# A change to a kernel

A Trainium2 kernel in raw Bass. Each change is traced through the code before it is run; then its result is given, and at the end why.

## The inputs

From the reference program:

~~~python
D_MODEL = 1024
BATCH = 1
SEQ = 512
DEPTH = 1
D_MIX = D_MODEL
D_REC = D_MIX // 2
D_ATT = D_MIX - D_REC
N_LRU_BLOCKS = 8
LRU_BLOCK = D_REC // N_LRU_BLOCKS
LRU_C = 8.0
CONV_WIDTH = 4
HEAD_DIM = 64
N_HEADS = D_ATT // HEAD_DIM
DILATED_PATTERNS = ((128, 1), (512, 4), (2048, 16))
ROPE_THETA = 10000.0
NORM_EPS = 1e-6
NEG_INF = -1e30
D_IN_PROJ = 2 * D_REC + 4 * D_ATT
SPLIT_IDX = (D_REC, 2 * D_REC, 2 * D_REC + D_ATT, 2 * D_REC + 2 * D_ATT, 2 * D_REC + 3 * D_ATT)
DEPTH_2 = 2
GRID_W = 64
CTX_LEN = 256
Q_BLOCK = 128
EPS = 1e-6
N_MOD = 6
A_HEADS = D_MODEL // 256
A_VDIM = 2 * HEAD_DIM
B_HEADS = D_MODEL // 128
B_KV_HEADS = B_HEADS // 4
B_GROUP = B_HEADS // B_KV_HEADS
A_Q = A_HEADS * 2 * HEAD_DIM
A_K = A_HEADS * 2 * HEAD_DIM
A_V = A_HEADS * A_VDIM
B_Q = B_HEADS * HEAD_DIM
B_K = B_KV_HEADS * HEAD_DIM
B_V = B_KV_HEADS * HEAD_DIM
EVEN_SPLITS = [A_Q, A_Q + A_K, A_Q + A_K + A_V, A_Q + A_K + A_V + B_Q, A_Q + A_K + A_V + B_Q + B_K]
MLA_NOPE = 64
def setup_inputs(seed=0):
    out = dict(first_inputs(seed))
    for name, value in second_inputs(seed + 1).items():
        if name != "x":
            out[name + "_2"] = value
    return out
def setup_inputs(seed=0):
    import zlib
    import numpy as np
    out = dict(_drawn_inputs(seed))
    spreads = {}
    factors = {'conv_b': 4.05,
     'b_rg_a': 8.0,
     'b_rg_x': 8.0,
     'b_ada_2': 4.578,
     'norm_mix_2': 3.808,
     'a_qk_norm_2': 6.244,
     'diff_lambda_2': 4.528,
     'a_subln_2': 2.972,
     'b_qk_norm_2': 8.0,
     'mla_q_norm_2': 8.0,
     'mla_kv_norm_2': 5.1,
     'mla_qk_norm_2': 8.0}
    for name, (base, spread) in spreads.items():
        noise = np.random.default_rng([zlib.crc32(name.encode()), seed]).standard_normal(out[name].shape)
        drawn = base * np.exp(spread * noise) if base else spread * noise
        out[name] = __import__('jax').numpy.asarray(drawn.astype(out[name].dtype))
    for name, factor in factors.items():
        out[name] = (out[name] * factor).astype(out[name].dtype)
    return out
~~~

## The kernel

This version passes the check below. Parts that the changes do not touch are left out, as marked.

~~~python
from contextlib import ExitStack
import numpy as np
import concourse.bass as bass
from concourse import mybir
ALU = mybir.AluOpType
ACT = mybir.ActivationFunctionType
F32 = mybir.dt.float32
FR = mybir.dt.float32r
I32 = mybir.dt.int32
U32 = mybir.dt.uint32
AX = mybir.AxisListType.X
D = 1024
# ... lines 13 to 35 left out
def constants():
    ident = np.eye(128, dtype=np.float32)
# ... lines 38 to 55 left out
        both = np.stack([c_, s_], 1).astype(np.float32)
        return both.reshape(4, 128, 2 * dim).transpose(1, 0, 2).reshape(128, 8 * dim)
    return {"k_ident": ident, "k_mask": mask.astype(np.float32), "k_sel": sel.reshape(128, 384), "k_inv": inv,
# ... lines 59 to 62 left out
        self.sems, self.n, self.found, self.bank = {}, {}, {}, {}
# ... lines 64 to 82 left out
    def read(self, *label):
        return self.c.sem(f"read{self.c.bank[label][0]}"), 1
    def bank_of(self, label):
        return self.c.bank[label][0]
    def wait_ge(self, name, *key):
        if name == "read":
            b, v = self.c.bank[key]
            name = f"read{b}"
        elif name == "full":
            name = f"full{self.c.bank[key][0]}"
            v = self.c.value(name, key)
        else:
            v = self.c.value(name, key)
        if self.seen.get(name, 0) < v:
            self.e.wait_ge(self.c.sem(name), v)
            self.seen[name] = v
# ... lines 99 to 101 left out
    def fill(self, b, *label):
        n = self.n.get(b, 0)
        if n and self.e.seen.get(f"read{b}", 0) < n:
            self.e.e.wait_ge(self.c.sem(f"read{b}"), n)
            self.e.seen[f"read{b}"] = n
        self.n[b] = n + 1
        self.c.bank[label] = (b, n + 1)
        return b
    def full(self, *label):
        return self.e.up(f"full{self.c.bank[label][0]}", *label)
def program(nc, T, out, known):
    ctx = ExitStack()
    with ctx:
        C = Counts(nc, ctx, known)
        v, s, g, pe, sp = nc.vector, nc.scalar, nc.gpsimd, nc.tensor, nc.sync
        V, S, G, P, Q = (Engine("V", v, C), Engine("S", s, C), Engine("G", g, C), Engine("P", pe, C),
                         Engine("Q", sp, C))
        K = Banks(P, C)
# ... lines 120 to 122 left out
        ctx.enter_context(nc.sbuf_tensor("gap0", [128, 15280], F32))
        RQ = ctx.enter_context(nc.sbuf_tensor("RQ", [128, 512], FR))
        ctx.enter_context(nc.sbuf_tensor("gap2", [128, 336], F32))
        RK = []
        for j in range(6):
            ctx.enter_context(nc.sbuf_tensor(f"gapk{j}", [128, 512], F32))
            RK.append(ctx.enter_context(nc.sbuf_tensor(f"RK{j}", [128, 512], FR)))
        PS = ctx.enter_context(nc.psum_tensor("PS", [128, 8, 512], F32))
        psf = PS[:].rearrange("p b n -> p (b n)")
        def bank(b):
            return PS[:, b, :]
# ... lines 134 to 147 left out
        M = Region(52, 11)
# ... lines 149 to 166 left out
        ident, sel, mask, inv = M.take(128), M.take(384), M.take(512), M.take(32)
# ... lines 168 to 349 left out
        def pe_ada_end(l, j, b, b2=None):
# ... lines 351 to 359 left out
            else:
                for hf, b_ in enumerate((b, b2)):
                    K.fill(b_, "adat", l, j, hf)
                    for k in range(4 * hf, 4 * hf + 4):
                        m = pe.transpose(bank(b_)[:, 128 * (k % 4):128 * (k % 4) + 128],
                                         row_mem(l, j)[:, perm(k) if j > 2 else slice(128 * k, 128 * k + 128)], ident)
# ... lines 366 to 476 left out
        def pe_hT(tag, behind=None, chunks=(0, 8)):
            n = chunks[0] * len(HTP[tag])
            xn_wait(P, tag)
            for c in range(*chunks):
                for pi, (j0, nj, m_) in enumerate(HTP[tag]):
                    b = K.fill(((4, 5, 2, 3) if tag in ("m0", "m1") else (4, 5, 6, 7))[n % 4], "hT", tag, c, pi)
                    n += 1
                    for j in range(nj):
                        m = pe.transpose(bank(b)[:, 128 * j:128 * j + 128],
                                         XN6[:, j0 + j, perm(c) if tag in ("m0", "m1") else
                                             slice(128 * c, 128 * c + 128)], ident)
                    m.then_inc(*K.full("hT", tag, c, pi))
                if behind:
                    behind(c)
# ... lines 491 to 493 left out
            e.wait_ge("mod", l, j1, 0 if l < 0 else 1)
        def hT_of(tag):
            return HT4 if tag == "n1" else HT6
        def dve_hT(tag):
            sh, sc = MC[NORM[tag][5][0]], MG[NORM[tag][5][1]]
            mod_wait(V, tag)
            n = 0
            for c in range(8):
                for pi, (j0, nj, m_) in enumerate(HTP[tag]):
                    n += 1
                    if n % 2:
                        V.wait_ge("full", "hT", tag, c, pi)
                        v.tensor_scalar(hT_of(tag)[:, c, 128 * j0:128 * (j0 + nj)],
                                        bank(V.bank_of(("hT", tag, c, pi)))[:, 0:128 * nj], sc[:, c, m_:m_ + 1],
                                        sh[:, c, m_:m_ + 1], ALU.mult, ALU.add).then_inc(*V.read("hT", tag, c, pi))
        def act_hT(tag):
            sh, sc = MC[NORM[tag][5][0]], MG[NORM[tag][5][1]]
            mod_wait(S, tag)
            n = 0
            for c in range(8):
                for pi, (j0, nj, m_) in enumerate(HTP[tag]):
                    n += 1
                    if n % 2 == 0:
                        S.wait_ge("full", "hT", tag, c, pi)
                        s.activation(hT_of(tag)[:, c, 128 * j0:128 * (j0 + nj)],
                                     bank(S.bank_of(("hT", tag, c, pi)))[:, 0:128 * nj], ACT.Identity,
                                     bias=sh[:, c, m_:m_ + 1], scale=sc[:, c, m_:m_ + 1])\
                            .then_inc(*S.read("hT", tag, c, pi))
        qp_use = [[], []]
        class Attn:
            def __init__(self, tag, units, Pb, Pt, masked=False, fill=(), fills=None, Rb=None):
                self.tag, self.units, self.Pb, self.Pt, self.masked = tag, units, Pb, Pt, masked
                self.Rb = Rb
                self.mx, self.den, self.rd = st(16), st(8), st(8)
                self.mixed = bool(units[-1].get("mix"))
                n = len(units)
                rest, self.fill = list(fill), []
                for i in range(n):
                    k = -(-len(rest) // (n - i))
                    self.fill.append(rest[:k])
                    rest = rest[k:]
                if fills is not None:
                    self.fill = [fills.get(i, []) for i in range(n)]
                for i, u in enumerate(units):
                    r_ = u.get("row")
                    if r_ is not None:
                        uses = qp_use[r_]
                        u["cell"] = QP[r_][len(uses) % 2]
                        n_ = 256 * r_ + 128 * (len(uses) % 2)
                        u["cellr"] = RQ[:, n_:n_ + 128]
                        u["cell_before"] = uses[-2] if len(uses) >= 2 else None
                        uses.append((tag, i))
        def pool_attn(A):
            for i, u in enumerate(A.units):
                r_ = u["row"]
                if u["cell_before"]:
                    G.wait_ge("full", "sc", *u["cell_before"])
                u["ready"](G)
                G.wait_ge("qz", 0)
                g.tensor_copy(u["cell"][64 * r_:64 * r_ + 64, :], u["q"]).then_inc(*G.up("qp", A.tag, i))
        def pe_scores(A, i):
            u = A.units[i]
            p0, nk = 2 * (i % 2), u["nk"]
            K.fill(p0, "sc", A.tag, i)
            if nk > 512:
                K.fill(p0 + 1, "sc2", A.tag, i)
                K.n[p0 + 1] -= 1
            u["ready"](P)
            if u.get("row") is not None:
                P.wait_ge("qp", A.tag, i)
            q = u["cell"] if u.get("row") is not None else u["q"]
            if u.get("khl"):
                at = 0
                for n0, n1, *parts in u["khl"]:
                    for n_, kk_ in enumerate(parts):
                        m = pe.matmul(PS[:, p0 + at // 512, 0:n1 - n0], u["cellr"], kk_[:, n0:n1], start=(n_ == 0),
                                      stop=(n_ == 1))
                    at += n1 - n0
            else:
                for a in range(0, nk, 512):
# ... lines 574 to 592 stand in the diff
            for step in range(n + 4):
                if step < n:
                    pe_scores(A, step)
                i = step - 2
                if 0 <= i < n and not A.units[i].get("skip"):
                    pe_turn_p(A, i)
                i = step - 3
                if 0 <= i < n and not A.units[i].get("skip"):
                    u = A.units[i]
                    nn = u["nk"] // 128
                    b = K.fill(6 + (i // 2 if A.mixed else i) % 2, "pv", A.tag, i)
                    P.wait_ge("read", "tr", A.tag, i)
                    u["vready"](P)
                    ptc = A.Pt[i % len(A.Pt)]
                    for k in range(nn):
                        m = pe.matmul(bank(b)[:, 0:128], ptc[:, 128 * k:128 * k + 128], u["v"](k), start=(k == 0),
                                      stop=(k == nn - 1))
                    m.then_inc(*K.full("pv", A.tag, i))
                i = step - 4
                if 0 <= i < n:
                    for it in A.fill[i]:
                        fill(it)
        def act_exp(A, i):
            u = A.units[i]
            nk, p0 = u["nk"], 2 * (i % 2)
            pc = A.Pb[i % len(A.Pb)]
            if i >= 4:
                if A.units[i - 4].get("skip"):
                    S.wait_ge("mix2", A.tag, i - 3)
                else:
                    S.wait_ge("full", "tr", A.tag, i - 4)
            if i >= 8:
                S.wait_ge("rd", A.tag, i - 8 + (i % 2 == 0 and A.Rb is not None))
            S.wait_ge("mx", A.tag, i)
            ex = s.activation(pc[:, 0:nk], pc[:, 0:nk] if A.masked else psf[:, 512 * p0:512 * p0 + nk], ACT.Exp,
                              bias=A.mx[:, i % 8:i % 8 + 1], accum_out=A.den[:, i % 8:i % 8 + 1])
            ex.then_inc(*(S.up("exp", A.tag, i) if A.masked else S.read("sc", A.tag, i)))
        def act_attn(A, fill=None):
            n = len(A.units)
            for step in range(n + 4):
                i = step - 1
                if A.mixed and 0 <= i < n and A.units[i].get("mix"):
                    pc = A.Pb[i % len(A.Pb)]
                    S.wait_ge("mixr", A.tag, i)
                    S.wait_ge("read", "sc", A.tag, i)
                    s.activation(pc[:, 0:A.units[i]["nk"]], pc[:, 0:A.units[i]["nk"]], ACT.Copy,
                                 scale=A.rd[:, i % 8:i % 8 + 1]).then_inc(*S.up("mixs", A.tag, i))
                if step < n:
                    act_exp(A, step)
                i = step - 2
                if 0 <= i < n and i % 2 == 0 and not A.units[i].get("skip"):
                    nk = A.units[i]["nk"]
                    if i >= len(A.Pt):
                        S.wait_ge("full", "pv", A.tag, i - len(A.Pt))
                    S.wait_ge("full", "tr", A.tag, i)
                    s.copy(A.Pt[i % len(A.Pt)][:, 0:nk], psf[:, 2048:2048 + nk]).then_inc(*S.read("tr", A.tag, i))
                i = step - 4
                if 0 <= i < n:
                    for it in A.fill[i]:
                        fill(it)
        def dve_max(A, i):
            u = A.units[i]
            nk, p0 = u["nk"], 2 * (i % 2)
            nm = A.mx[:, i % 8:i % 8 + 1]
            sc_ = psf[:, 512 * p0:512 * p0 + nk]
            V.wait_ge("full", "sc", A.tag, i)
            if i >= 8:
                V.wait_ge("exp", A.tag, i - 8) if A.masked else V.wait_ge("read", "sc", A.tag, i - 8)
            if A.masked:
                if i >= 4:
                    V.wait_ge("full", "tr", A.tag, i - 4)
                v.tensor_tensor_reduce(out=A.Pb[i % len(A.Pb)][:, 0:nk], in0=sc_, in1=mask[:, u["moff"]:u["moff"] + nk],
                                       scale=1.0, scalar=-3e38, op0=ALU.add, op1=ALU.max, accum_out=nm)\
                    .then_inc(*V.read("sc", A.tag, i))
                V.wait_ge("read", "sc", A.tag, i)
                v.tensor_scalar(nm, nm, -1.0, None, ALU.mult).then_inc(*V.up("mx", A.tag, i))
            else:
                v.tensor_reduce(nm, sc_, AX, ALU.max, negate=True).then_inc(*V.up("mx", A.tag, i))
        def dve_mid(A, i):
            rd = A.rd[:, i % 8:i % 8 + 1]
# ... lines 673 to 678 left out
        def dve_attn(A, fill=None):
            n = len(A.units)
            for step in range(n + 4):
# ... lines 682 to 687 left out
                if odd:
                    nk = A.units[i]["nk"]
                    pc, p_ = A.Pb[i % len(A.Pb)], A.Pb[(i - 1) % len(A.Pb)]
                    V.wait_ge("mixs", A.tag, i)
                    v.scalar_tensor_tensor(pc[:, 0:nk], p_[:, 0:nk], A.rd[:, (i - 1) % 8:(i - 1) % 8 + 1], pc[:, 0:nk],
# ... lines 693 to 696 left out
                if 0 <= i < n and i % 2 and not A.units[i].get("skip"):
                    nk = A.units[i]["nk"]
                    k = i - (len(A.Pt) if not A.mixed else 2 * len(A.Pt))
                    if not A.mixed and i >= len(A.Pt):
                        V.wait_ge("full", "pv", A.tag, i - len(A.Pt))
                    if A.mixed and i >= 2:
                        V.wait_ge("full", "pv", A.tag, i - 2)
                    V.wait_ge("full", "tr", A.tag, i)
                    v.tensor_copy(A.Pt[i % len(A.Pt)][:, 0:nk], psf[:, 2048:2048 + nk])\
                        .then_inc(*V.read("tr", A.tag, i))
                i = step - 3
                if 0 <= i < n and not A.units[i].get("skip"):
                    u = A.units[i]
                    b, vo, dv = V.bank_of(("pv", A.tag, i)), u.get("vo", 0), u["dv"]
                    V.wait_ge("full", "pv", A.tag, i)
                    if A.mixed:
                        v.tensor_copy(u["out"], bank(b)[:, vo:vo + dv]).then_inc(*V.read("pv", A.tag, i))
                    else:
                        V.wait_ge("rd", A.tag, i)
                        v.tensor_scalar(u["out"], bank(b)[:, vo:vo + dv], A.rd[:, i % 8:i % 8 + 1], None, ALU.mult)\
                            .then_inc(*V.read("pv", A.tag, i))
                i = step - 4
                if 0 <= i < n:
                    for it in A.fill[i]:
                        fill(it)
        def pool_pairs(A, fill=None):
            n = len(A.units)
            for step in range(n + 4):
                if step < n and A.units[step].get("row") is not None:
                    u = A.units[step]
                    r_ = u["row"]
                    if u["cell_before"]:
                        G.wait_ge("full", "sc", *u["cell_before"])
                    u["ready"](G)
                    G.wait_ge("qz", 0)
                    if step >= 4 and step % 2 == 0:
                        G.wait_ge("rb", A.tag, step - 3)
                    own, other = u["cellr"][64 * r_:64 * r_ + 64, :], u["cellr"][64 - 64 * r_:128 - 64 * r_, :]
                    g.tensor_copy(own, u["q"]).then_inc(*G.up("qh", A.tag, step))
                    G.wait_ge("qh", A.tag, step)
                    g.tensor_tensor(other, u["q"], own.bitcast(F32), ALU.subtract).then_inc(*G.up("qp", A.tag, step))
                i = step - 2
                if i % 2 and 0 <= i < n:
                    if A.units[i].get("row") is not None:
                        G.wait_ge("qp", A.tag, min(step, n - 1))
                    G.wait_ge("rd", A.tag, i)
                    if i >= 4:
                        G.wait_ge("full", "tr", A.tag, i - 4)
                    g.tensor_copy(A.Rb[i // 2 % 2].rearrange("p (r f) -> p r f", r=2),
                                  A.rd[:, (i - 1) % 8:(i - 1) % 8 + 2].unsqueeze(2).broadcast_to([128, 2, 64]))\
                        .then_inc(*G.up("rb", A.tag, i))
                i = step - 4
                if 0 <= i < n:
                    for it in A.fill[i]:
                        fill(it)
        def pe_pairs(A, fill=None):
            n = len(A.units)
            for step in range(n + 4):
                if step < n:
                    pe_scores(A, step)
                i = step - 4
                if 0 <= i < n:
                    for it in A.fill[i]:
                        fill(it)
                i = step - 2
                if 0 <= i < n:
                    if i % 2:
                        P.wait_ge("rb", A.tag, i)
                    pe_turn_p(A, i, A.Rb[i // 2 % 2] if i % 2 else None)
                i = step - 3
                if i % 2 and 0 <= i < n:
                    nn = A.units[i]["nk"] // 128
                    b = K.fill(6, "pv", A.tag, i)
                    P.wait_ge("read", "tr", A.tag, i)
                    A.units[i]["vready"](P)
                    for k in range(nn):
                        for r_ in range(2):
                            u = A.units[i - 1 + r_]
                            ptc = A.Pt[(i - 1 + r_) % len(A.Pt)]
                            m = pe.matmul(bank(b)[64 * r_:64 * r_ + 64, 0:128], u["v"](k),
                                          ptc[:, 128 * k:128 * k + 128], start=(k == 0), stop=(k == nn - 1),
                                          tile_position=(0, 64 * r_))
                    m.then_inc(*K.full("pv", A.tag, i))
        def pt_free(e, A, i):
            k = i - len(A.Pt)
            if k >= 0:
                e.wait_ge("read" if k % 2 else "full", "pv", A.tag, k + 1 - k % 2)
        def act_pairs(A, fill=None):
            n = len(A.units)
            for step in range(n + 4):
                i = step - 4
                if 0 <= i < n:
                    for it in A.fill[i]:
                        fill(it)
                i = step - 2
                if i % 2 and 0 <= i < n:
# ... lines 793 to 799 stand in the diff
            n = len(A.units)
            for step in range(n + 4):
                if step < n:
                    dve_max(A, step)
                i = step - 1
                if i % 2 and 0 <= i < n:
                    a = (i - 1) % 8
                    V.wait_ge("read", "sc", A.tag, i - 1)
                    V.wait_ge("read", "sc", A.tag, i)
                    if i >= 8:
                        V.wait_ge("rb", A.tag, i - 8)
                    v.reciprocal(A.rd[:, a:a + 2], A.den[:, a:a + 2]).then_inc(*V.up("rd", A.tag, i))
                i = step - 4
                if 0 <= i < n:
                    for it in A.fill[i]:
                        fill(it)
                i = step - 2
                if i % 2 == 0 and 0 <= i < n:
                    nk = A.units[i]["nk"]
                    pt_free(V, A, i)
                    V.wait_ge("full", "tr", A.tag, i)
                    v.tensor_copy(A.Pt[i % len(A.Pt)][:, 0:nk], psf[:, 2048:2048 + nk])\
                        .then_inc(*V.read("tr", A.tag, i))
                i = step - 3
                if i % 2 and 0 <= i < n:
                    b = V.bank_of(("pv", A.tag, i))
                    nk = A.units[i]["nk"]
                    V.wait_ge("read", "tr", A.tag, i)
                    V.wait_ge("full", "pv", A.tag, i)
                    v.tensor_tensor(A.units[i]["out"], bank(b)[:, 0:128], A.Pt[i % len(A.Pt)][:, nk:nk + 128], ALU.mult)\
                        .then_inc(*V.read("pv", A.tag, i))
        OUTP = {"oute": 6, "outo": 4}
        def ot_parts(key):
            return [(c, j0, nj) for c in range(4) for (j0, nj) in ((0, 4), (4, 2))] if key == "oute" else []
        def pe_outproj(key, O, OT):
            nts = OUTP[key]
            for k, (c, j0, nj) in enumerate(ot_parts(key)):
                b = K.fill(4 + k % 2, "ot", key, k)
                for j in range(nj):
                    m = pe.transpose(bank(b)[:, 128 * j:128 * j + 128], O[:, j0 + j, 128 * c:128 * c + 128], ident)
                m.then_inc(*K.full("ot", key, k))
            n = 0
            k = len(ot_parts(key))
            if k:
                P.wait_ge("read", "ot", key, k - 1)
                P.wait_ge("read", "ot", key, k - 2)
            for h in range(2):
                weight_wait(P, (key, h))
                w = weight((key, h))
                for j in range(nts):
                    b = K.fill(n % 4, key, h, j)
                    n += 1
                    for c in range(8):
                        m = pe.matmul(bank(b), OT[:, c, 128 * j:128 * j + 128], w[:, c, :], start=(c == 0),
                                      stop=(c == 7))
                    m.then_inc(*K.full(key, h, j))
        def act_outproj(key, OT, scale_blk):
            for k, (c, j0, nj) in enumerate(ot_parts(key)):
                if k % 2 == 0:
                    S.wait_ge("full", "ot", key, k)
                    src = bank(S.bank_of(("ot", key, k)))[:, 0:128 * nj]
                    dst = OT[:, c, 128 * j0:128 * (j0 + nj)]
                    if scale_blk is not None and c < 4:
                        s.activation(dst, src, ACT.Copy, scale=scale_blk).then_inc(*S.read("ot", key, k))
                    else:
                        s.copy(dst, src).then_inc(*S.read("ot", key, k))
        def dve_outproj(key, OT, scale_blk, tmps, l):
            nts = OUTP[key]
            for k, (c, j0, nj) in enumerate(ot_parts(key)):
                if k % 2:
                    V.wait_ge("full", "ot", key, k)
                    src = bank(V.bank_of(("ot", key, k)))[:, 0:128 * nj]
                    dst = OT[:, c, 128 * j0:128 * (j0 + nj)]
                    if scale_blk is not None and c < 4:
                        v.tensor_scalar(dst, src, scale_blk, None, ALU.mult).then_inc(*V.read("ot", key, k))
                    else:
                        v.tensor_copy(dst, src).then_inc(*V.read("ot", key, k))
            for gi, si, np_ in ada_groups(l, 2):
                V.wait_ge("read", "adab", l, 2, gi, 1)
            n = 0
# ... lines 880 to 909 left out
        def sp_loads_c():
            sp.dma_start(ident, T["k_ident"]).then_inc(*Q.up("dc", "x", by=16))
# ... lines 912 to 949 left out
        def pe_colc():
            P.wait_ge("dc", "x")
            K.fill(7, "colc")
            pe.transpose(bank(7)[:, 0:24], rowsc, ident[0:24, 0:24]).then_inc(*K.full("colc"))
        def pe_cols():
            P.wait_ge("d0", "x")
            K.fill(7, "col")
            pe.transpose(bank(7)[:, 0:NROWS - 24], rows, ident[0:NROWS - 24, 0:NROWS - 24]).then_inc(*K.full("col"))
# ... lines 958 to 960 left out
        def pe_bcols():
            P.wait_ge("d2", "x")
            K.fill(5, "bcol")
            pe.transpose(bank(5)[:, 0:48], brows, ident[0:48, 0:48]).then_inc(*K.full("bcol"))
            K.fill(4, "pcol")
            for k in range(8):
                m = pe.transpose(bank(4)[:, 6 * k:6 * k + 6], prows[:, perm(k)], ident[0:6, 0:6])
# ... lines 968 to 1007 left out
        def pe_pos():
            P.wait_ge("pos", 0)
            K.fill(6, "pos")
            pe.transpose(bank(6)[:, 0:4], pos_f, ident[0:4, 0:4]).then_inc(*K.full("pos"))
# ... lines 1012 to 1066 left out
        def act_win_cols(n, dst):
            S.wait_ge("full", "ada", -1, 1, 1)
            for c in range(4):
                S.wait_ge("full", "win", n, c)
                s.copy(dst[:, c, :], bank(S.bank_of(("win", n, c)))).then_inc(*S.read("win", n, c))
# ... lines 1072 to 1196 left out
        def pe_qk_turn(n, j):
            b = K.fill(6 + j % 2, "qk", n, j)
            P.wait_ge("rope", n, j)
            for c in range(4):
                m = pe.transpose(bank(b)[:, 128 * c:128 * c + 128], stg[j % 2][:, 128 * c:128 * c + 128], ident)
# ... lines 1202 to 1224 left out
        def act_win_rows():
            for n in range(2, 6):
                for j in range(4):
# ... lines 1228 to 1232 left out
                    if n >= 4:
                        S.wait_ge("full", "win", n, j)
                        s.copy((vv if n == 4 else gb)[:, j, :], bank(S.bank_of(("win", n, j))))\
# ... lines 1236 to 1248 left out
        def dve_s16():
            v.tensor_tensor(S16, ident[:, 0:16], ident[:, 32:48], ALU.add).then_inc(*V.up("s16"))
            for k in (64, 96):
                V.wait_ge("s16")
                v.tensor_tensor(S16, S16, ident[:, k:k + 16], ALU.add).then_inc(*V.up("s16", k))
        def pool_wr(l):
            if l == 0:
                G.wait_ge("full", "sc", "eb", 46)
# ... lines 1257 to 1275 left out
        for h in range(8):
            for j in range(4):
                r0, c = 64 * (h % 2), h // 2
                units.append(dict(q=qT[r0:r0 + 64, c, 128 * j:128 * j + 128], k=kT[:, c, :], row=h % 2, vo=r0,
                                  nk=128 * (j + 1), moff=384 - 128 * j, dv=64, ready=qk_ready, vready=vv_ready,
# ... lines 1281 to 1341 left out
        def dve_yb():
            V.wait_ge("sgb", 3)
            for i in (30, 31):
                V.wait_ge("read", "pv", "a1", i)
# ... lines 1346 to 1366 left out
        def pe_ybT():
            P.wait_ge("yb", "n", 3)
            for c in range(4):
                b = K.fill(4 + c % 2, "ybT", c)
                for j in range(4):
                    m = pe.transpose(bank(b)[:, 128 * j:128 * j + 128], OO[:, j, 128 * c:128 * c + 128], ident)
# ... lines 1373 to 1474 left out
        behind = [(1, 4), (1, 5)]
        for ij in [(i, j) for i in (0, 1) for j in range(4)] + [(i, j) for i in (2, 3, 4) for j in range(6)]:
            EVEN.append(("mm", *ij))
            if len(behind) > (0 if ij[0] == 2 else 1):
                EVEN.append(("ht", *behind.pop(0)))
            if ij[0] != 2:
                EVEN.append(("hn", *ij))
                behind.append(ij)
        EVEN += [("ht", *ij) for ij in behind]
# ... lines 1484 to 1488 left out
        def pe_even():
            nb_ = 0
            for kind, *ij in EVEN:
# ... lines 1492 to 1505 left out
                elif kind == "ht":
# ... lines 1507 to 1510 left out
                    for k in range(4 if i < 4 else 2):
                        m = pe.transpose(bank(b)[:, 128 * k:128 * k + 128], U_[:, 128 * k:128 * k + 128], ident)
                    m.then_inc(*K.full("hturn", i, j))
        def act_even():
            S.wait_ge("full", "mixb", 3, 1)
            for kind, *ij in EVEN:
                if kind == "hT":
                    act_hT("ne")
                elif kind == "mm":
                    i, j = ij
                    if i == 2:
                        S.wait_ge("full", "even", i, j)
                        s.copy(VV[:, j, 0:512], bank(S.bank_of(("even", i, j)))).then_inc(*S.read("even", i, j))
                    if i == 4:
                        S.wait_ge("full", "even", i, j)
                        s.copy(VV[:, j, 512:640], bank(S.bank_of(("even", i, j)))[:, 128:256])\
# ... lines 1527 to 1537 left out
                elif kind == "ht":
# ... lines 1539 to 1541 left out
                    s.copy(QK[:, blk:blk + nb_, 128 * j:128 * j + 128],
# ... lines 1543 to 1595 left out
        for j in range(6):
            k0, nk = (0, 768) if j < 4 else (512, 256)
            for h in range(4):
                for c in range(2):
                    units.append(dict(q=QK[64 * c:64 * c + 64, h, 128 * j:128 * j + 128], k=QK[:, 4 + h, k0:k0 + nk],
                                      row=c, nk=nk, dv=128, ready=QK_ready, vready=VV_ready,
# ... lines 1602 to 1608 left out
        def act_khl(i):
# ... lines 1610 to 1612 left out
            for n, (n0, n1, a, src) in enumerate(khl(kv, 0, r)):
                s.copy(a, src).then_inc(*S.up("kh", kv, r, n))
# ... lines 1615 to 1621 left out
        for j in range(6):
            k0, nk = (0, 768) if j < 4 else (512, 256)
            for h in range(8):
# ... lines 1625 to 1630 left out
                units.append(dict(q=QK[64 * r:64 * r + 64, 8 + h // 2, 128 * j:128 * j + 128],
                                  khl=hl if j < 4 else hl[1:], row=r, nk=nk, ready=kready, vready=VV_ready,
                                  v=lambda k, h=h, k0=k0: VV[:, k0 // 128 + k, 512 + 64 * (h // 4):576 + 64 * (h // 4)],
                                  out=OT[:, 4 + h // 2, 128 * j:128 * j + 128]))
        ATB = Attn("eb", units, Pb4, [AR[:, H0 + 3072:H0 + 4096], GB[0], GB[3]], Rb=RbA,
# ... lines 1636 to 1641 left out
        def act_fillB(it):
            if it[0] == "sq":
                j = it[1]
                S.wait_ge("read", "pv", "ea", 45)
                S.wait_ge("read", "pv", "ea", 47)
# ... lines 1647 to 1670 left out
        def pe_oute():
            P.wait_ge("subo", 5)
            P.wait_ge("read", "pv", "eb", 47)
# ... lines 1674 to 1703 left out
        def pe_topk(l):
# ... lines 1705 to 1715 left out
            for j in range(4):
                m = pe.transpose(bank(7)[0:16, 128 * j:128 * j + 128], aff[:, j, :], ident)
            m.then_inc(*K.full("tk", l, 0))
            if nts == 6:
                K.fill(6, "tk", l, 1)
                for j in range(2):
                    m = pe.transpose(bank(6)[0:16, 128 * j:128 * j + 128], aff[:, 4 + j, :], ident)
                m.then_inc(*K.full("tk", l, 1))
        def pe_idx(l):
            K.fill(7, "ix", l, 0)
            P.wait_ge("topk", l)
            pe.transpose(bank(7)[0:64, 0:16], idxf[0:16, :], ident[0:16, 0:16])
            pe.transpose(bank(7)[0:64, 16:32], vals[0:16, :], ident[0:16, 0:16]).then_inc(*K.full("ix", l, 0))
            if l == 0:
                K.fill(6, "ix", l, 1)
                pe.transpose(bank(6)[0:32, 32:48], idxf[32:48, 0:32], ident[32:48, 32:48])
                pe.transpose(bank(6)[0:32, 48:64], vals[32:48, 0:32], ident[32:48, 32:48])\
# ... lines 1733 to 1814 left out
        def pe_experts0():
            xs, _ = moe_mem(0)
            turns = [0]
            def turn_x(e):
                P.wait_ge(f"gath{e % 3}", 0, e)
                for hf in range(2):
                    turns[0] += 1
                    b = K.fill(6 + turns[0] % 2, "tx", 0, e, hf)
                    for k in range(4):
                        m = pe.transpose(bank(b)[:, 96 * k:96 * k + 96], xs[e % 3][:, perm(4 * hf + k)],
                                         ident[0:96, 0:96])
                    m.then_inc(*K.full("tx", 0, e, hf))
            def turn_a(e):
# ... lines 1828 to 1830 left out
                for c in range(4):
                    o_ = 256 * (c // 2) + c % 2
                    m = pe.transpose(bank(b)[:, 128 * c:128 * c + 128], acL[e % 2][:, o_:o_ + 255:2], ident)
# ... lines 1834 to 1837 left out
                for c in range(2):
                    m = pe.transpose(bank(b)[:, 128 * c:128 * c + 128], acC[e % 2][:, c::2], ident)
# ... lines 1840 to 1890 left out
        def act_experts0():
            for kind, e, h in moe_order():
# ... lines 1893 to 1899 left out
                if kind == "turn_a":
# ... lines 1901 to 1903 left out
                    s.copy(aL0[e % 2], bank(S.bank_of(("ta", 0, e))).rearrange("p (k c) -> p k c", c=128))\
                        .then_inc(*S.read("ta", 0, e))
                    S.wait_ge("full", "tc", 0, e)
                    s.copy(aC0[e % 2], bank(S.bank_of(("tc", 0, e)))[:, 0:256].rearrange("p (k c) -> p k c", c=128))\
# ... lines 1908 to 1966 left out
        def pe_experts1():
            xs, _ = moe_mem(1)
            nb_ = 0
            for kind, e, h in moe_order():
                if kind == "turn_x":
# ... lines 1972 to 1974 left out
                    for k in range(8):
                        m = pe.transpose(bank(b)[:, 64 * k:64 * k + 64], xs[e % 3][:, perm(k)], ident[0:64, 0:64])
                    m.then_inc(*K.full("tx", 1, e))
                elif kind == "turn_a":
# ... lines 1979 to 1981 left out
                    for c in range(4):
                        m = pe.transpose(bank(b)[:, 128 * c:128 * c + 128], ac1[e % 2][:, c::4], ident)
# ... lines 1984 to 2007 left out
        def act_experts1():
            for kind, e, h in moe_order():
# ... lines 2010 to 2015 left out
                if kind == "turn_a":
# ... lines 2017 to 2019 left out
                    s.copy(aF1[e % 2], bank(S.bank_of(("ta", 1, e))).rearrange("p (k c) -> p k c", c=128))\
# ... lines 2021 to 2195 left out
        def pe_xT(j):
            P.wait_ge(f"xr{j}", 0)
            for hf in range(2):
                b = K.fill(4 + hf, "xT", j, hf)
                for k in range(4):
                    m = pe.transpose(bank(b)[:, 128 * k:128 * k + 128],
                                     XALL[:, j, 512 * hf + 128 * k:512 * hf + 128 * k + 128], ident)
# ... lines 2203 to 2232 left out
        def pe_odd():
# ... lines 2234 to 2246 left out
            for kind, *a in ODD:
# ... lines 2248 to 2259 left out
                elif kind == "C":
# ... lines 2261 to 2263 left out
                    for c in range(0 if j < 4 else 2, 3):
                        m = pe.transpose(bank(b)[:, 128 * c:128 * c + 128], raw[:, j, 128 * c:128 * c + 128], ident)
# ... lines 2266 to 2391 left out
        def grp_free(e, gi):
            if gi >= 2:
                e.wait_ge("full", "pv", "o", 16 * (gi - 2) + 15)
        def pe_up(gi, i):
            if 0 <= i - LAG[gi] < 10:
# ... lines 2397 to 2402 left out
                for h in range(4):
                    m = pe.transpose(bank(b)[0:96, 128 * h:128 * h + 128], U_[:, 96 * h:96 * h + 96], ident)
# ... lines 2405 to 2422 left out
        def act_up(gi, i):
            if 0 <= i - LAG[gi] < 10:
# ... lines 2425 to 2428 left out
                s.copy(GRP[gi % 2][0 if isq else 1][:, :, 128 * j:128 * j + 128],
                       bank(S.bank_of(("ut", gi, k)))[0:96, :].rearrange("p (h t) -> p h t", h=4)).then_inc(*S.read("ut", gi, k))
            if i < 10:
# ... lines 2432 to 2436 left out
                if isq:
                    s.copy(A_[:, 0:384], up_[:, 0:384]).then_inc(*S.up("upA", gi, i))
                    s.activation(U_, up_[:, 0:384], ACT.Square).then_inc(*S.read("up", gi, i))
                else:
                    s.copy(A_, up_).then_inc(*S.up("upA", gi, i))
# ... lines 2442 to 2532 left out
        for gi in range(4):
# ... lines 2534 to 2538 left out
            for hp in range(2):
                for j in range(4):
                    for hh in (2 * hp, 2 * hp + 1):
                        units.append(dict(q=qTg[:, hh, 128 * j:128 * j + 128], k=kTg[:, hh, :], nk=768, ready=ready,
# ... lines 2543 to 2549 left out
        def tensor():
# ... lines 2551 to 2578 left out
            P.wait_ge("read", "pv", "o", 63)
            pe_outproj("outo", None, OT4)
            pe_moe(1)
        def vector():
# ... lines 2583 to 2612 left out
            V.wait_ge("full", "pv", "ea", 47)
# ... lines 2614 to 2622 left out
        def scalar():
# ... lines 2624 to 2649 left out
            S.wait_ge("full", "pv", "ea", 47)
# ... lines 2651 to 2660 left out
        def gpsimd():
# ... lines 2662 to 2673 left out
            G.wait_ge("read", "pv", "o", 63)
# ... lines 2675 to 2678 left out
        def sync():
            for i, (key, src) in enumerate(LOADS):
# ... lines 2681 to 2697 left out
                if key[0:3] in (("ada", 0, 3), ("ada", 0, 4)):
                    Q.wait_ge("full", "pv", "eb", 47)
# ... lines 2700 to 2711 left out
                if key == ("ada", 1, 3, 1):
                    Q.wait_ge("full", "pv", "o", 47)
                    Q.wait_ge("upk", 3, 5)
                    Q.wait_ge("upU", 3, 9)
                if key == ("ada", 1, 4, 0):
                    Q.wait_ge("full", "pv", "o", 63)
# ... lines 2718 to 2765 left out
~~~

## The check

Each version is built for the chip and then run in the instruction-level simulator with its race detector on. The run must end, and the outputs must be finite and agree with the reference within bounds. A version can fail by a data race, a semaphore race, a deadlock, NaN or inf, wrong values, a read of memory that it has not written, or a refusal by the build. The simulator fills memory that was never written with NaN and refuses most reads of bytes that still belong to an earlier tile. The race detector takes semaphore waits and drains, with what follows from them, as order. Queue order serves between TensorE's matmuls and transposes, except in the row-tile case below; on another engine it does not order a compute instruction's write after an earlier compute instruction's read, whatever the distance. It also counts as data races, when nothing orders them, two engines on one PSUM bank and 32-partition quadrant, reads included; two matmuls from different row tiles of one tiling mode into one bank and quadrant; and two Pool instructions in which different Q7 cores both read or both write the same 16 partitions, the cores being counted from each operand's start partition. A wait on an engine's compute instruction covers its earlier compute instructions. Most reads of SBUF or PSUM bytes last written under another tensor's name are refused, padding included.

## Change 1, to the kernel above

~~~diff
--- before.py
+++ after.py
@@ -574,19 +574,21 @@
                     e_ = min(nk, a + 512)
                     m = pe.matmul(PS[:, p0 + a // 512, 0:e_ - a], q, u["k"][:, a:e_], start=True, stop=True)
             m.then_inc(*K.full("sc", A.tag, i))
+        def turn_at(A, i):
+            return 3200 if A.tag == "eb" and i % 2 else 2048
         def pe_turn_p(A, i, behind=None):
             pc = A.Pb[i % len(A.Pb)]
-            K.fill(4, "tr", A.tag, i)
+            K.fill(7 if turn_at(A, i) > 2048 else 4, "tr", A.tag, i)
             if A.units[i].get("mix"):
                 P.wait_ge("mix2", A.tag, i)
             else:
                 P.wait_ge("exp", A.tag, i) if A.masked else P.wait_ge("read", "sc", A.tag, i)
+            a = turn_at(A, i)
             for k in range(A.units[i]["nk"] // 128):
-                m = pe.transpose(PS[:, 4 + k // 4, 128 * (k % 4):128 * (k % 4) + 128],
-                                 pc[:, 128 * k:128 * k + 128], ident)
+                m = pe.transpose(psf[:, a + 128 * k:a + 128 * k + 128], pc[:, 128 * k:128 * k + 128], ident)
             if behind is not None:
                 k = A.units[i]["nk"] // 128
-                m = pe.transpose(PS[:, 4 + k // 4, 128 * (k % 4):128 * (k % 4) + 128], behind, ident)
+                m = pe.transpose(psf[:, a + 128 * k:a + 128 * k + 128], behind, ident)
             m.then_inc(*K.full("tr", A.tag, i))
         def pe_attn(A, fill=None):
             n = len(A.units)
@@ -793,7 +795,8 @@
                     nk = A.units[i]["nk"] + 128
                     pt_free(S, A, i)
                     S.wait_ge("full", "tr", A.tag, i)
-                    s.copy(A.Pt[i % len(A.Pt)][:, 0:nk], psf[:, 2048:2048 + nk]).then_inc(*S.read("tr", A.tag, i))
+                    a = turn_at(A, i)
+                    s.copy(A.Pt[i % len(A.Pt)][:, 0:nk], psf[:, a:a + nk]).then_inc(*S.read("tr", A.tag, i))
                 if step < n:
                     act_exp(A, step)
         def dve_pairs(A, fill=None):
~~~

### Trace

1. Hunks in order.
- `turn_at(A, i)`: new helper. It returns float column 3200 of `psf` for odd units of tag "eb", otherwise 2048.
- `pe_turn_p`: the fill bank becomes 7 for odd "eb" units and stays 4 otherwise. The transposes and the `behind` transpose now write `psf[:, a + 128*k ...]`. This moves the counters full/read from bank 4 to bank 7 for odd "eb" units.
- `act_pairs`: the ACT copy into `A.Pt[i % len(A.Pt)]` reads `psf[:, a:a + nk]` with nk = unit nk + 128.

2. Addresses. `PS` is `[128, 8, 512]`, so `psf` has 4096 columns. For tag "eb" units with j < 4, nk is 768, so six blocks run 3200..3967 and `behind` runs 3968..4095. The last column is 4095, so nothing is out of bounds. Bank 6 covers 3072..3583, so block k=0 lands at bank 6 columns 128..255, k=1 at 256..383, k=2 at 384..511, and k=3 starts at 3584, bank 7 column 0. No single transpose crosses a bank. With nk=256 the two blocks and `behind` fill 3200..3583, which lies wholly in bank 6. For even units a=2048 gives bank `4 + k // 4`, column `128 * (k % 4)`, as before. Operands are unchanged in kind: PE writes PSUM and ACT reads PSUM.

3. So odd "eb" turns use bank 6 (columns 128..511) and usually bank 7, but `K.fill` names only bank 7. Who else uses bank 6? In `pe_pairs`: `b = K.fill(6, "pv", A.tag, i)` with matmuls into `bank(b)[64 * r_:64 * r_ + 64, 0:128]`. Columns are disjoint (0..127 against 128..511), so no bytes are overwritten. The quadrants are the same: the transposes write all 128 partitions, and the pv output covers all four quadrants. The Trainium skill's PSUM page states that two engines on one bank and quadrant at once collide even at disjoint columns, reads against reads included. The order between PE turns, DVE pv reads and ACT turn reads in bank 6 therefore has to be found.

4. ACT read of turn i against PE write of pv i. The PE does `P.wait_ge("read", "tr", A.tag, i)` before the pv matmuls. The label of odd i maps to bank 7, so this is read7, incremented by the ACT copy of unit i. That pair is ordered.

5. PE write of turn i against ACT read of turn i-2: `K.fill(7, ...)` waits for read7 of the previous fill, the copy of i-2. Ordered. PE against PE in bank 6 is queue order: pv i-2 is issued at step i+1 and turn i at step i+2. Could the two row groups of pv matter? `tile_position=(0, 64 * r_)` differs only in the column tile, so no row-tile pair arises from it.

6. DVE read of pv i-2 against PE write of turn i. Take i=3. PE step 4 issues turn 2, then pv 1 into bank 6. PE step 5 issues scores 5, `A.fill[1]`, `P.wait_ge("rb", A.tag, 3)`, then turn 3 into 3200.., whose first three blocks are in bank 6. DVE reads pv 1 with `v.tensor_tensor(A.units[i]["out"], bank(b)[:, 0:128], ...)` at DVE step 4 (step-3 = 1), after `V.wait_ge("full", "pv", A.tag, 1)`. Does anything make the PE wait for that read before turn 3?
- `K.fill(7)` waits for read7, the ACT copy of turn 1. It says nothing of DVE's pv read, which increments read6.
- `P.wait_ge("read", "sc", A.tag, 3)`: this is the ACT exp of unit 3, which waits on mx 3, made by DVE at step 3. Too early.
- rb 3: Pool waits on `rd` 3. DVE issues the reciprocal for i=3 at step 4 (step-1 = 3), ahead of the pv read in the same step. So rd 3 does not cover it. Pool's other wait, `qp` of step 5, follows from `full sc`, `ready` and its own copy; `rb` of step-3 is taken on even steps only.
- pe_scores(5): bank 2 and its fill wait on read sc 3, again the ACT exp.
The only PE wait on read6 is the next `K.fill(6, "pv", A.tag, 3)` at step 6, after turn 3. The left-out lines hold the fill lists; a fill item on the PE could carry a wait, which cannot be seen. Nothing printed orders the pair.

7. A middle trip, i=25: pv 23 at PE step 26, turn 25 at step 27; DVE does rd 25 and then, at the same step 26, the even-unit copy and the pv 23 read. The same picture. Last, i=47: pv 45 at step 48, turn 47 at step 49; rd 47 at DVE step 48 is again before the pv 45 read. Before the change bank 6 had only pv in it, so the pairing is new.

8. The ACT copy of turn i reads bank 6 as well. ACT waits on `full tr i` and `pt_free(S, A, i)`; for i=3 with three Pt buffers, k=0 gives `full` of pv 1, a PE event, not DVE's read of pv 1. So ACT reading 3200.. and DVE reading 3072..3199 are also unordered: read against read in one bank and quadrant.

9. Waits that the moved counter took away. Formerly turn i (odd) filled bank 4 and so waited for DVE's copy of turn i-1. Now that wait comes only from the fill of turn i+1 at step i+3, just before pv i. For i=47 there is no unit 48: at step 50 `0 <= i < n` fails for turn 48. The PE's last wait on read4 was at step 48, for the copy of unit 44. pv 47 reads `A.Pt[46 % 3]`, which DVE writes at its step 48 after rd 47, and the PE waits only on read7 of turn 47. On printed lines that SBUF read is unordered with the write too. For i < 47 the bank 4 fill closes it.

10. Semaphore counts: in "eb" read4 is now incremented by DVE only and read7 by ACT, one each per fill, and `C.bank` supplies the matching bank to every waiter, including `G.wait_ge("full", "tr", ...)` and act_exp's wait at i-4. No count mismatch or deadlock appears; waits are fewer, not circular.

11. Weighing: numerically the columns do not overlap, and the build has no visible cause to refuse. The first fault met is in "eb" at unit 3: PE transposes (and later the ACT copy) in bank 6 while DVE's read of pv 1 in bank 6 is unordered. The race detector counts this as a data race whatever the timing. The Pt race at unit 47 comes later and is of the same class. The forecast is a data race as a PSUM bank conflict.

Verdict before the run: it fails with a data race (chance of passing: 4 in 100).

### Result

The version failed with a data race.

~~~text
PsumBankConflict: PSUM bank conflict (core 0): DVE READ(PS) and the earlier PE WRITE(PS) both use PSUM bank 6, partitions 0-31, and nothing orders them: the earlier instruction is PE instruction #1432 and engine DVE is only synchronized with PE instructions through #1425.
Prior Instruction I-2071 :  PE Matmult out=[dt.float32@PS_set+3456:[[4096, 128], [1, 128]]] in=[dt.float32@AR_set+13312:[[52992, 128], [1, 128]], dt.float32@AR_set+24832:[[52992, 128], [1, 128]]] start_tensor_calc=True stop_tensor_calc=True is_transpose=True tile_size=(128, 128) tile_position=(0, 0) 
Current Instruction I-10977 : DVE TensorTensor wait:S[s_full6]>=57 out=[dt.float32@AR_set+31488:[[52992, 128], [1, 128]]] in=[dt.float32@PS_set+3072:[[4096, 128], [1, 128]], dt.float32@AR_set+6912:[[52992, 128], [1, 128]]] op=AluOpType.mult  update:S[s_read6]++1
~~~

## Trying a fix

Step 6 found it: the prior line's PE write at 3456 is block k=2 of an odd turn at 3200; the current line's DVE multiply reads pv at 3072, waiting full6>=57. The turn must await bank 6's read6; at unit 47 that wait closes step 9's gap too.

~~~diff
--- before.py
+++ after.py
@@ -580,4 +580,7 @@
             pc = A.Pb[i % len(A.Pb)]
             K.fill(7 if turn_at(A, i) > 2048 else 4, "tr", A.tag, i)
+            if turn_at(A, i) > 2048:
+                K.fill(6, "tr2", A.tag, i)
+                K.n[6] -= 1
             if A.units[i].get("mix"):
                 P.wait_ge("mix2", A.tag, i)
~~~

Like sc2, the added fill waits for read6 and then restores the count. Turn i thus follows DVE's read of pv i-2 and, earlier in that DVE step, the copy of turn i-1, so unit 47's Pt read is ordered. DVE needs only PE work of step i+1 there, so no cycle appears. Unit 1 also awaits bank 6's earlier users. The remaining risk is a left-out fill item holding bank 7 open. Chance of passing: 83 in 100.

The patched version passed the check.

The run confirms that the wait on read6 closes the reported race; the patched version was not run on a chip. The patch cures the fault. "closes step 9's gap too" is false: `K.fill(6, "pv", A.tag, i)` already ordered that copy. An odd turn from unit 3 on again waits for DVE's copy of turn i-1, and now also for its pv i-2 read.

## Why change 1 failed

The rule that decides is in the stated check and in the Trainium skill's PSUM page: two engines on one bank and quadrant collide even at disjoint columns. Before the change, odd turns kept to banks 4 and 5, away from pv. That page measured error 1004 and wrong reader data, so a run on a chip would be harmed when the accesses overlap; not run here on a chip.

The trace in hindsight. Step 6 decided it.

Step 9 is false. "the PE waits only on read7 of turn 47" misses `K.fill(6, "pv", A.tag, i)`: for unit 47 it waits on read6 of pv 45. DVE issues its copy of unit 46 before that pv 45 read in step 48, so the `A.Pt[46 % 3]` write is covered. "comes only from the fill of turn i+1" falls with it, and so does step 11's "The Pt race at unit 47 comes later and is of the same class". The named second fault existed in neither the failing nor the patched version.

Step 8's ACT and DVE reads were unordered in the failing version; in the patched version ACT's copy follows the turn, and the turn now follows DVE's read. Step 6 left unseen fill items open; the message settles that none ordered the reported pair.

To carry over. When PSUM output moves to other columns, list every bank and 32-partition quadrant it touches and check that something orders the write against every access of another engine there, even where the columns are disjoint. A fill that names one bank waits only on that bank's counter.
